# A change to a kernel

A Trainium2 kernel in Tile. Each change is traced through the code before it is run; then its result is given, and at the end why.

## The inputs

From the reference program:

~~~python
D_MODEL = 1024
BATCH = 1
SEQ = 1024
DEPTH = 2
N_MIXERS = 2
EXPAND = 2
D_INNER = EXPAND * D_MODEL
POOL_WINDOWS = (2, 4, 8, 16)
N_POOL_GROUPS = len(POOL_WINDOWS)
POOL_GROUP_DIM = D_INNER // N_POOL_GROUPS
SB_HEADS = 16
SB_QK_DIM = 64
SB_V_DIM = D_INNER // SB_HEADS
SB_QK_WIDTH = SB_HEADS * SB_QK_DIM
Q_BLOCK = 128
RMS_EPS = 1e-6
N_POOL_LAYERS = (DEPTH + 1) // 2
N_SB_LAYERS = DEPTH // 2
kernel_name = "hybrid_pool_stickbreaking_trunk"
_drawn_inputs = setup_inputs
def setup_inputs(seed: int = 0) -> dict:
    key = jax.random.key(seed)
    ks = jax.random.split(key, 10)
    f32 = jnp.float32
    x = jax.random.normal(ks[0], (BATCH, SEQ, D_MODEL), f32)
    norm_g = 1.0 + 0.02 * jax.random.normal(ks[1], (DEPTH, D_MODEL), f32)
    pool_w_in = jax.random.normal(ks[2], (N_POOL_LAYERS, D_MODEL, 2 * D_INNER), f32) * D_MODEL ** -0.5
    pool_w = jax.random.normal(ks[3], (N_POOL_LAYERS, N_POOL_GROUPS, POOL_GROUP_DIM, POOL_GROUP_DIM), f32) * POOL_GROUP_DIM ** -0.5
    pool_scale = 1.0 + 0.02 * jax.random.normal(ks[4], (N_POOL_LAYERS, D_INNER), f32)
    pool_w_out = jax.random.normal(ks[5], (N_POOL_LAYERS, D_INNER, D_MODEL), f32) * D_INNER ** -0.5
    sb_w_in = jax.random.normal(ks[6], (N_SB_LAYERS, D_MODEL, 2 * SB_QK_WIDTH + 2 * D_INNER), f32) * D_MODEL ** -0.5
    sb_w_out = jax.random.normal(ks[7], (N_SB_LAYERS, D_INNER, D_MODEL), f32) * D_INNER ** -0.5
    norm_f = 1.0 + 0.02 * jax.random.normal(ks[8], (D_MODEL,), f32)
    return {"x": x, "norm_g": norm_g, "pool_w_in": pool_w_in, "pool_w": pool_w,
            "pool_scale": pool_scale, "pool_w_out": pool_w_out, "sb_w_in": sb_w_in,
            "sb_w_out": sb_w_out, "norm_f": norm_f}
def setup_inputs(seed=0):
    import zlib
    import numpy as np
    out = dict(_drawn_inputs(seed))
    spreads = {}
    factors = {'norm_g': 3.125, 'pool_scale': 5.804, 'norm_f': 2.996}
    for name, (base, spread) in spreads.items():
        noise = np.random.default_rng([zlib.crc32(name.encode()), seed]).standard_normal(out[name].shape)
        drawn = base * np.exp(spread * noise) if base else spread * noise
        out[name] = __import__('jax').numpy.asarray(drawn.astype(out[name].dtype))
    for name, factor in factors.items():
        out[name] = (out[name] * factor).astype(out[name].dtype)
    return out
~~~

## The kernel

This version passes the check below.

~~~python
import math
from contextlib import ExitStack
import concourse.bass as bass
import concourse.tile as tile
from concourse import mybir
from concourse.masks import make_identity
from concourse._compat import with_exitstack
F32 = mybir.dt.float32
F32R = mybir.dt.float32r
AF = mybir.ActivationFunctionType
ALU = mybir.AluOpType
PSUM = bass.MemoryType.PSUM
P = 128
S = 1024
D = 1024
DI = 2048
NT = S // P
NK = D // P
NH = 16
DK = 64
WINDOWS = (2, 4, 8, 16)
EPS = 1e-6
ZSCALE = 1.0 / math.sqrt(DK)
@with_exitstack
def trunk(ctx, tc, x, g, pw, pg, psc, pwo, sqk, sv, sz, swo, nf, out):
    nc = tc.nc
    act = nc.scalar.activation
    const = ctx.enter_context(tc.tile_pool(name="const", bufs=1))
    resid = ctx.enter_context(tc.tile_pool(name="resid", bufs=1))
    wraw = ctx.enter_context(tc.tile_pool(name="wraw", bufs=2))
    wspl = ctx.enter_context(tc.tile_pool(name="wspl", bufs=5))
    small = ctx.enter_context(tc.tile_pool(name="small", bufs=4))
    ps_d = ctx.enter_context(tc.tile_pool(name="ps_d", bufs=3, space=PSUM))
    ps_q = ctx.enter_context(tc.tile_pool(name="ps_q", bufs=2, space=PSUM))
    ps_t = ctx.enter_context(tc.tile_pool(name="ps_t", bufs=2, space=PSUM))
    ps_o = ctx.enter_context(tc.tile_pool(name="ps_o", bufs=1, space=PSUM))
    h = resid.tile([P, NT, D], F32, name="h")
    uh = resid.tile([P, NK, S], F32R, name="uh")
    ul = resid.tile([P, NK, S], F32R, name="ul")
    xv = x.rearrange("(t p) c -> t p c", p=P)
    for t in range(NT):
        nc.sync.dma_start(h[:, t, :], xv[t])
    g_sb = const.tile([P, 2 * NK], F32, name="g_sb")
    nc.scalar.dma_start(g_sb, g)
    sc_sb = const.tile([P, DI // P], F32, name="sc_sb")
    nc.scalar.dma_start(sc_sb, psc)
    ident = const.tile([P, P], F32, name="ident")
    make_identity(nc, ident)
    mhalf = const.tile([P, 1], F32, name="mhalf")
    nc.gpsimd.memset(mhalf, -0.5)
    ratio = {}
    for w in WINDOWS:
        r = const.tile([P, w - 1], F32, name=f"ratio{w}")
        for j in range(w - 1):
            nc.gpsimd.memset(r[:, j:j + 1], w / (w - 1 - j))
        ratio[w] = r
    def mm3(ps, lh, ll, rh, rl, start, stop):
        nc.tensor.matmul(ps, lhsT=lh, rhs=rh, start=start, stop=False)
        nc.tensor.matmul(ps, lhsT=lh, rhs=rl, start=False, stop=False)
        nc.tensor.matmul(ps, lhsT=ll, rhs=rh, start=False, stop=stop)
    def load_w(*srcs):
        tiles = []
        for src in srcs:
            n = src.shape[-1]
            raw = wraw.tile([P, D], F32, name="w_raw")
            nc.sync.dma_start(raw[:, :n], src)
            for c in range(0, n, 512):
                wh = wspl.tile([P, 512], F32R, name="w_hi")
                wl = wspl.tile([P, 512], F32R, name="w_lo")
                act(wh, raw[:, c:c + 512], AF.Copy)
                nc.vector.tensor_tensor(wl, raw[:, c:c + 512], wh, ALU.subtract)
                tiles.append((wh, wl))
        return tiles
    def rstd_of(t):
        ssq = small.tile([P, 2], F32, name="ssq")
        for n in range(2):
            junk = ps_q.tile([P, 512], F32, name="pq")
            act(junk, h[:, t, n * 512:n * 512 + 512], AF.Square, accum_out=ssq[:, n:n + 1])
        sm = small.tile([P, 1], F32, name="sm")
        nc.vector.tensor_tensor(sm, ssq[:, 0:1], ssq[:, 1:2], ALU.add)
        ms = small.tile([P, 1], F32, name="ms")
        nc.vector.tensor_scalar(ms, sm, 1.0 / D, EPS, ALU.mult, ALU.add)
        rs = small.tile([P, 1], F32, name="rs")
        nc.gpsimd.tensor_tensor(rs, ms, mhalf, ALU.pow)
        return rs
    def normed(t, xt):
        rs = rstd_of(t)
        nc.vector.tensor_scalar_mul(xt, h[:, t, :], rs)
    def transposed(layer, half, xn):
        for k in range(NK):
            tp = ps_t.tile([P, 512], F32, name="pt")
            for j in range(4):
                nc.tensor.transpose(tp[:, j * P:(j + 1) * P], xn[j][:, k * P:(k + 1) * P], ident)
            gc = g_sb[:, layer * NK + k:layer * NK + k + 1]
            cs = slice(half * 512, half * 512 + 512)
            act(uh[:, k, cs], tp, AF.Copy, scale=gc)
            nc.vector.scalar_tensor_tensor(
                ul[:, k, cs], in0=tp, scalar=gc, in1=uh[:, k, cs], op0=ALU.mult, op1=ALU.subtract)
    def proj_ch(w2, half):
        ps = ps_d.tile([P, 512], F32, name="pd")
        cs = slice(half * 512, half * 512 + 512)
        for k in range(NK):
            wh, wl = w2[k // 4]
            ks = slice(k % 4 * P, k % 4 * P + P)
            mm3(ps, wh[:, ks], wl[:, ks], uh[:, k, cs], ul[:, k, cs], k == 0, k == NK - 1)
        return ps
    def gate(w2, half, t):
        ps = proj_ch(w2, half)
        act(t, ps, AF.Sigmoid)
        nc.vector.tensor_tensor(t, ps, t, ALU.mult)
    def out_proj(ys, w4, t):
        for n in range(2):
            po = ps_d.tile([P, 512], F32, name="pd")
            for i, (yh, yl) in enumerate(ys):
                wh, wl = w4[2 * i + n]
                mm3(po, yh, yl, wh, wl, i == 0, i == 1)
            cs = slice(n * 512, n * 512 + 512)
            nc.vector.tensor_tensor(h[:, t, cs], po, h[:, t, cs], ALU.add)
    with tc.tile_pool(name="l0", bufs=2) as l0:
        def xn_tile(t):
            return l0.tile([P, S + 16], F32, name="xb" if t % 2 else "wsum")[:, :D]
        def xb_block(gi, c, w2, pooled):
            w = WINDOWS[gi]
            xb = l0.tile([P, S + 16], F32, name="xb")
            nc.gpsimd.memset(xb[:, S:], 0.0)
            for half in range(2):
                ps = proj_ch(w2, half)
                act(xb[:, half * 512:half * 512 + 512], ps, AF.Copy)
            cur, d = xb, 1
            while d < w:
                nxt = l0.tile([P, S + 16], F32, name="wsum")
                n = S + 16 - 2 * d + 1 if 2 * d < w else S
                n = min(n, S + 16 - d)
                nc.vector.tensor_tensor(nxt[:, :n], cur[:, :n], cur[:, d:d + n], ALU.add)
                cur, d = nxt, 2 * d
            nc.vector.tensor_tensor(cur[:, S - w + 1:S], cur[:, S - w + 1:S], ratio[w], ALU.mult)
            nc.vector.scalar_tensor_tensor(
                cur[:, :S], in0=cur[:, :S], scalar=1.0 / w, in1=xb[:, :S], op0=ALU.mult, op1=ALU.subtract)
            act(pooled[0][:, c, :], cur[:, :S], AF.Copy)
            nc.vector.tensor_tensor(pooled[1][:, c, :], cur[:, :S], pooled[0][:, c, :], ALU.subtract)
        def mixed(gi, o, pooled, t0):
            kb = gi * 4 + o
            (gh, gl), = load_w(pg[kb])
            yh = l0.tile([P, S], F32R, name="y_h", bufs=4)
            yl = l0.tile([P, S], F32R, name="y_l", bufs=4)
            for half in range(2):
                cs = slice(half * 512, half * 512 + 512)
                ps = ps_d.tile([P, 512], F32, name="pd")
                for i in range(4):
                    ks = slice(i * P, (i + 1) * P)
                    mm3(ps, gh[:, ks], gl[:, ks], pooled[0][:, i, cs], pooled[1][:, i, cs], i == 0, i == 3)
                nc.vector.scalar_tensor_tensor(
                    t0[:, cs], in0=ps, scalar=sc_sb[:, kb:kb + 1], in1=t0[:, cs], op0=ALU.mult, op1=ALU.mult)
                act(yh[:, cs], t0[:, cs], AF.Copy)
                nc.vector.tensor_tensor(yl[:, cs], t0[:, cs], yh[:, cs], ALU.subtract)
            return yh, yl
        def y_of(ys, t):
            ts_ = slice(t * P, (t + 1) * P)
            return [(yh[:, ts_], yl[:, ts_]) for yh, yl in ys]
        for half in range(2):
            xn = []
            for t in range(4 * half, 4 * half + 4):
                xn.append(xn_tile(t))
                normed(t, xn[-1])
            transposed(0, half, xn)
        late = None
        for gi in range(len(WINDOWS)):
            pooled = [l0.tile([P, 4, S], F32R, name=f"pooled_{i}", bufs=1) for i in range(2)]
            for c in range(4):
                xb_block(gi, c, load_w(pw[gi * 4 + c]), pooled)
                if late and c == 0:
                    late()
            ys = []
            for o in range(4):
                w2 = load_w(pw[16 + gi * 4 + o])
                t0 = l0.tile([P, S], F32, name="t0")
                for half in range(2):
                    gate(w2, half, t0[:, half * 512:half * 512 + 512])
                if o == 2:
                    late()
                ys.append(mixed(gi, o, pooled, t0))
                if o % 2:
                    def late(ys=ys[-2:], kb=gi * 4 + o - 1, ts_=range(NT)):
                        w4 = load_w(pwo[kb], pwo[kb + 1])
                        for t in ts_:
                            out_proj(y_of(ys, t), w4, t)
        w4 = load_w(pwo[14], pwo[15])
        for half in (1, 0):
            xn = []
            for t in range(4 * half, 4 * half + 4):
                out_proj(y_of(ys[-2:], t), w4, t)
                xn.append(xn_tile(t))
                normed(t, xn[-1])
            transposed(1, half, xn)
    with tc.tile_pool(name="l1", bufs=1) as l1:
        NPAIR = NH // 2
        qk, vt, gt, yt = {}, {}, {}, {}
        def qk_item(head):
            w2 = load_w(sqk[head])
            yield
            for half in (1, 0):
                ps = ps_d.tile([P, 512], F32, name="pd")
                cs = slice(half * 512, half * 512 + 512)
                for k in range(NK):
                    wh, wl = w2[k // 4]
                    ks = slice(k % 4 * P, k % 4 * P + P)
                    mm3(ps, wh[:, ks], wl[:, ks], uh[:, k, cs], ul[:, k, cs], k == 0, k == NK - 1)
                    if k % 2 and k < NK - 1:
                        yield
                q2 = l1.tile([P, 512], F32R, name="q2", bufs=4)
                kh = l1.tile([P, 512], F32R, name="kh", bufs=4)
                kl = l1.tile([P, 512], F32R, name="kl", bufs=4)
                act(kh[64:], ps[64:], AF.Copy)
                nc.vector.tensor_tensor(kl[64:], ps[64:], kh[64:], ALU.subtract)
                act(q2[:64], ps[:64], AF.Copy)
                nc.vector.tensor_tensor(q2[64:], ps[:64], q2[:64], ALU.subtract)
                nc.sync.dma_start(kh[:64].bitcast(F32), kh[64:].bitcast(F32))
                nc.sync.dma_start(kl[:64].bitcast(F32), kl[64:].bitcast(F32))
                qk[head, half] = (q2, kh, kl)
                yield
        def z_item(head):
            w2 = load_w(sz[head])
            yield
            for half in (1, 0):
                ps = ps_d.tile([P, 512], F32, name="pd")
                cs = slice(half * 512, half * 512 + 512)
                for k in range(NK):
                    wh, wl = w2[k // 4]
                    ks = slice(k % 4 * P, k % 4 * P + P)
                    mm3(ps, wh[:, ks], wl[:, ks], uh[:, k, cs], ul[:, k, cs], k == 0, k == NK - 1)
                    if k % 2 and k < NK - 1:
                        yield
                t1 = l1.tile([P, 512], F32, name="t1", bufs=4)
                act(t1, ps, AF.Sigmoid)
                nc.vector.tensor_tensor(t1, ps, t1, ALU.mult)
                gt[head, half] = t1
                yield
        v_w = {}
        def v_item(pr, pieces):
            if pr not in v_w:
                v_w[pr] = load_w(sv[2 * pr], sv[2 * pr + 1])
                yield
            for m in pieces:
                ps = ps_d.tile([P, 512], F32, name="pd")
                for tt in range(2):
                    ts_ = slice((2 * m + tt) * P, (2 * m + tt + 1) * P)
                    pv = ps[:, tt * 256:(tt + 1) * 256]
                    for k in range(NK):
                        wh, wl = v_w[pr][k // 2]
                        ks = slice(k % 2 * 256, k % 2 * 256 + 256)
                        mm3(pv, uh[:, k, ts_], ul[:, k, ts_], wh[:, ks], wl[:, ks], k == 0, k == NK - 1)
                        if k == 3 or (k == 7 and tt == 0):
                            yield
                vh = l1.tile([P, 2, 256], F32R, name="v_h", bufs=6)
                vl = l1.tile([P, 2, 256], F32R, name="v_l", bufs=6)
                pv = ps.rearrange("p (t c) -> p t c", t=2)
                act(vh, pv, AF.Copy)
                nc.vector.tensor_tensor(vl, pv, vh, ALU.subtract)
                vt[pr, m] = (vh, vl)
                yield
        o_w = {}
        def out_item(pr, pieces, last=False):
            if pr not in o_w:
                o_w[pr] = load_w(swo[2 * pr], swo[2 * pr + 1])
                yield
            for m in pieces:
                for tt in range(2):
                    ts_ = slice(tt * P, (tt + 1) * P)
                    ys = [(yt[2 * pr + a, m][0][:, ts_], yt[2 * pr + a, m][1][:, ts_]) for a in range(2)]
                    out_proj(ys, o_w[pr], 2 * m + tt)
                    if last:
                        finish(2 * m + tt)
                    yield
        nfb = []
        ov = out.rearrange("(t p) c -> t p c", p=P)
        def finish(t):
            if not nfb:
                b = wraw.tile([P, D], F32, name="w_raw")
                nc.sync.dma_start(b, nf.broadcast_to([P, D]))
                nfb.append(b)
            rs = rstd_of(t)
            nc.vector.scalar_tensor_tensor(
                h[:, t, :], in0=h[:, t, :], scalar=rs, in1=nfb[0], op0=ALU.mult, op1=ALU.mult)
            nc.sync.dma_start(ov[t], h[:, t, :])
        def groups(p):
            return [range(2 * p, 4), range(4, 8)] if p < 2 else [range(2 * p, 8)]
        class Slot:
            def __init__(self, head, p, gi, ks):
                self.head, self.p, self.gi, self.ks = head, p, gi, ks
                self.first, self.last = gi == 0, gi == len(groups(p)) - 1
                self.a = [None, None]
        carry = {}
        acc = {}
        def scores(s, r):
            i = 2 * s.p + r
            q2 = qk[s.head, i // 4][0]
            _, kh, kl = qk[s.head, s.ks[0] // 4]
            b0 = max(i, s.ks[0])
            n = (s.ks[-1] + 1 - b0) * P
            m = max(n, 256)
            k1 = (s.ks[-1] % 4 + 1) * P
            ql = q2[:, i % 4 * P:i % 4 * P + P]
            ps = ps_q.tile([P, 512], F32, name="pq")
            nc.tensor.matmul(ps[:, :m], lhsT=ql, rhs=kh[:, k1 - m:k1], start=True, stop=False)
            nc.tensor.matmul(ps[:, :m], lhsT=ql, rhs=kl[:, k1 - m:k1], start=False, stop=True)
            pz = ps[:, m - n:m]
            om = l1.tile([P, 513], F32, name="om", bufs=4)
            nc.gpsimd.memset(om[:, 0:1], 1.0)
            act(om[:, 1:1 + n], pz, AF.Sigmoid, scale=-ZSCALE)
            act(pz, pz, AF.Sigmoid, scale=ZSCALE)
            if s.first:
                nc.gpsimd.affine_select(
                    out=om[:, 1:1 + P], in_=om[:, 1:1 + P], pattern=[[1, P]], base=0,
                    channel_multiplier=-1, compare_op=ALU.is_gt, fill=1.0)
            nc.vector.tensor_tensor_scan(
                out=om[:, :1 + n], data0=om[:, :1 + n], data1=om[:, :1 + n],
                initial=1.0 if s.first else carry[r], op0=ALU.mult, op1=ALU.bypass)
            carry[r] = om[:, n:n + 1]
            nc.vector.tensor_tensor(om[:, :n], pz, om[:, :n], ALU.mult)
            if s.first:
                nc.gpsimd.affine_select(
                    out=om[:, :P], in_=om[:, :P], pattern=[[1, P]], base=0,
                    channel_multiplier=-1, compare_op=ALU.is_gt, fill=0.0)
            s.a[r] = (om, b0)
        def turned(s, jp):
            j0 = s.ks[2 * jp]
            tp = ps_t.tile([P, 512], F32, name="pt")
            cut = j0 < s.a[1][1]
            for c, (r, j) in enumerate(((0, j0), (0, j0 + 1), (1, j0 + 1), (1, j0))):
                om, b0 = s.a[r]
                if j >= b0:
                    nc.tensor.transpose(tp[:, c * P:(c + 1) * P], om[:, (j - b0) * P:(j - b0 + 1) * P], ident)
            ah = l1.tile([P, 512], F32R, name="at_h", bufs=3)
            al = l1.tile([P, 512], F32R, name="at_l", bufs=3)
            n = 512
            if cut:
                n = 384
                nc.gpsimd.memset(ah[:, n:].bitcast(F32), 0.0)
                nc.gpsimd.memset(al[:, n:].bitcast(F32), 0.0)
            act(ah[:, :n], tp[:, :n], AF.Copy)
            nc.vector.tensor_tensor(al[:, :n], tp[:, :n], ah[:, :n], ALU.subtract)
            return ah, al
        def weighed(s, jp, ah, al):
            pr, a = divmod(s.head, 2)
            if s.first and jp == 0:
                acc["po"] = ps_o.tile([P, 256], F32, name="po")
            po = acc["po"]
            end = s.last and 2 * jp + 2 == len(s.ks)
            vh, vl = vt[pr, s.ks[2 * jp] // 2]
            vs = slice(a * P, (a + 1) * P)
            def cols(t, j):
                if j:
                    return t[:, P:3 * P]
                return t.rearrange("p (c q) -> p c q", q=P)[:, 0:4:3, :]
            for j in range(2):
                mm3(po, vh[:, j, vs], vl[:, j, vs], cols(ah, j), cols(al, j),
                    s.first and jp == 0 and j == 0, end and j == 1)
            if end:
                t1 = gt[s.head, s.p // 2][:, s.p % 2 * 256:s.p % 2 * 256 + 256]
                nc.vector.tensor_tensor(t1, po, t1, ALU.mult)
                yh = l1.tile([P, 256], F32R, name="y_h", bufs=9)
                yl = l1.tile([P, 256], F32R, name="y_l", bufs=9)
                act(yh, t1, AF.Copy)
                nc.vector.tensor_tensor(yl, t1, yh, ALU.subtract)
                yt[s.head, s.p] = (yh, yl)
        order = []
        for pr in range(NPAIR):
            nxt = pr + 1
            a_list = [(("v", pr, 0), v_item(pr, (1, 0)))]
            if pr:
                a_list += [(("o", pr - 1), out_item(pr - 1, (3, 2, 1, 0)))]
            a_list += [(("q", 2 * pr + 1), qk_item(2 * pr + 1)), (("z", 2 * pr + 1), z_item(2 * pr + 1))]
            b_list = []
            if nxt < NPAIR:
                b_list = [(("q", 2 * nxt), qk_item(2 * nxt)), (("z", 2 * nxt), z_item(2 * nxt)),
                          (("v", nxt, 1), v_item(nxt, (3, 2)))]
            order += [a_list, b_list]
        head0 = [(("q", 0), qk_item(0)), (("z", 0), z_item(0)), (("v", 0, 1), v_item(0, (3, 2)))]
        QUANTA = {"q": 9, "z": 9, "v": 9, "o": 9}
        queue = []
        done = set()
        def dense():
            while queue:
                key, gen = queue[0]
                try:
                    next(gen)
                    return True
                except StopIteration:
                    done.add(key)
                    queue.pop(0)
            return False
        def need(key):
            while key not in done:
                assert queue
                dense()
        queue += head0
        while dense():
            pass
        slots = []
        for head in range(NH):
            ps_ = (3, 2, 1, 0)
            for p in ps_:
                for gi, ks in enumerate(groups(p)):
                    slots.append(Slot(head, p, gi, ks))
        def needs(s):
            pr = s.head // 2
            need(("q", s.head))
            need(("z", s.head))
            need(("v", pr, 1))
            if s.p < 2:
                need(("v", pr, 0))
        per_head = len(slots) // NH
        scores(slots[0], 0)
        scores(slots[0], 1)
        rate = 0
        for n, s in enumerate(slots):
            if n % per_head == 0:
                left = sum(QUANTA[key[0]] for key, _ in queue)
                queue += order[s.head]
                total = left + sum(QUANTA[key[0]] for key, _ in order[s.head])
                rate = total / (per_head * 6)
                due = 0.0
            steps = []
            if n + 1 < len(slots):
                steps += [lambda r=r: scores(slots[n + 1], r) for r in range(2)]
            got = {}
            njp = len(s.ks) // 2
            for jp in range(njp):
                steps.append(lambda jp=jp: got.__setitem__(jp, turned(s, jp)))
            for jp in range(njp):
                steps.append(lambda jp=jp: weighed(s, jp, *got[jp]))
            needs(s)
            for i, step in enumerate(steps):
                if i < 2 and n + 1 < len(slots):
                    need(("q", slots[n + 1].head))
                step()
                due += rate * 6 / len(steps)
                while due >= 1:
                    dense()
                    due -= 1
        while dense():
            pass
        queue += [(("o", NPAIR - 1), out_item(NPAIR - 1, (3, 2, 1, 0), True))]
        while dense():
            pass
def _blocks(w, rows, cols):
    import numpy as np
    K, N = w.shape
    w = w.reshape(K // rows, rows // P, P, N // cols, cols)
    return np.ascontiguousarray(w.transpose(3, 0, 2, 1, 4)).reshape(-1, P, rows // P * cols)
def kernel(x, norm_g, pool_w_in, pool_w, pool_scale, pool_w_out, sb_w_in, sb_w_out, norm_f):
    import numpy as np
    import concourse.bacc as bacc
    from concourse.bass_utils import run_bass_kernel_spmd
    a = {}
    a["x"] = np.ascontiguousarray(x[0, ::-1, :])
    a["g"] = np.ascontiguousarray(norm_g.reshape(2 * NK, P).T)
    a["pw"] = _blocks(pool_w_in[0], D, P)
    a["pg"] = np.concatenate([_blocks(pool_w[0, i], 512, P) for i in range(4)])
    a["psc"] = np.ascontiguousarray(pool_scale[0].reshape(DI // P, P).T)
    a["pwo"] = np.ascontiguousarray(pool_w_out[0].reshape(DI // P, P, D))
    q, k, v, z = np.split(sb_w_in[0], [1024, 2048, 4096], axis=1)
    qk = np.concatenate([q.reshape(D, NH, DK), k.reshape(D, NH, DK)], axis=2).reshape(D, 2048)
    a["sqk"] = _blocks(qk, D, P)
    a["sv"] = _blocks(v, 512, 256)
    a["sz"] = _blocks(z, D, P)
    a["swo"] = np.ascontiguousarray(sb_w_out[0].reshape(DI // P, P, D))
    a["nf"] = np.ascontiguousarray(norm_f.reshape(1, D))
    nc = bacc.Bacc("TRN2", target_bir_lowering=False, num_devices=1, dynamic_dma_scratch_size=1024)
    arrays, args = {}, []
    for name, v_ in a.items():
        arrays[f"in_{name}"] = v_
        args.append(nc.dram_tensor(f"in_{name}", v_.shape, mybir.dt.from_np(v_.dtype), kind="ExternalInput").ap())
    args.append(nc.dram_tensor("out_0", (S, D), F32, kind="ExternalOutput").ap())
    with tile.TileContext(nc) as tc:
        trunk(tc, *args)
    r = run_bass_kernel_spmd(nc, [arrays], core_ids=[0])
    return np.ascontiguousarray(r.results[0]["out_0"][::-1]).reshape(1, S, D)
~~~

## The check

Each version is built for the chip and then run in the instruction-level simulator with its race detector on. The run must end, and the outputs must be finite and agree with the reference within bounds. A version can fail by a data race, a semaphore race, a deadlock, NaN or inf, wrong values, a read of memory that it has not written, or a refusal by the build. The simulator fills memory that was never written with NaN and refuses most reads of bytes that still belong to an earlier tile. Tile gives a tile its slot at its first write; tiles of one tag take their slots in the order in which the code first writes them, while other ready work may be reordered; a deadlock over slots is found when the kernel is built. The race detector takes semaphore waits and drains, with what follows from them, as order. Queue order serves between TensorE's matmuls and transposes, except in the row-tile case below; on another engine it does not order a compute instruction's write after an earlier compute instruction's read, whatever the distance. It also counts as data races, when nothing orders them, two engines on one PSUM bank and 32-partition quadrant, reads included; two matmuls from different row tiles of one tiling mode into one bank and quadrant; and two Pool instructions in which different Q7 cores both read or both write the same 16 partitions, the cores being counted from each operand's start partition. A wait on an engine's compute instruction covers its earlier compute instructions. Most reads of SBUF or PSUM bytes last written under another tensor's name are refused, padding included.

## Change 1, to the kernel above

~~~diff
--- before.py
+++ after.py
@@ -22,7 +22,7 @@
 EPS = 1e-6
 ZSCALE = 1.0 / math.sqrt(DK)
 @with_exitstack
-def trunk(ctx, tc, x, g, pw, pg, psc, pwo, sqk, sv, sz, swo, nf, out):
+def trunk(ctx, tc, x, xt, g, pw, pg, psc, pwo, sqk, sv, sz, swo, nf, out):
     nc = tc.nc
     act = nc.scalar.activation
     const = ctx.enter_context(tc.tile_pool(name="const", bufs=1))
@@ -37,15 +37,14 @@
     h = resid.tile([P, NT, D], F32, name="h")
     uh = resid.tile([P, NK, S], F32R, name="uh")
     ul = resid.tile([P, NK, S], F32R, name="ul")
-    xv = x.rearrange("(t p) c -> t p c", p=P)
-    for t in range(NT):
-        nc.sync.dma_start(h[:, t, :], xv[t])
     g_sb = const.tile([P, 2 * NK], F32, name="g_sb")
     nc.scalar.dma_start(g_sb, g)
     sc_sb = const.tile([P, DI // P], F32, name="sc_sb")
     nc.scalar.dma_start(sc_sb, psc)
     ident = const.tile([P, P], F32, name="ident")
     make_identity(nc, ident)
+    ones = const.tile([P, P], F32, name="ones")
+    nc.gpsimd.memset(ones, 1.0)
     mhalf = const.tile([P, 1], F32, name="mhalf")
     nc.gpsimd.memset(mhalf, -0.5)
     ratio = {}
@@ -71,10 +70,10 @@
                 nc.vector.tensor_tensor(wl, raw[:, c:c + 512], wh, ALU.subtract)
                 tiles.append((wh, wl))
         return tiles
-    def rstd_of(t):
+    def rstd_of(t, pool=ps_q, tag="pq"):
         ssq = small.tile([P, 2], F32, name="ssq")
         for n in range(2):
-            junk = ps_q.tile([P, 512], F32, name="pq")
+            junk = pool.tile([P, 512], F32, name=tag)
             act(junk, h[:, t, n * 512:n * 512 + 512], AF.Square, accum_out=ssq[:, n:n + 1])
         sm = small.tile([P, 1], F32, name="sm")
         nc.vector.tensor_tensor(sm, ssq[:, 0:1], ssq[:, 1:2], ALU.add)
@@ -96,18 +95,14 @@
             act(uh[:, k, cs], tp, AF.Copy, scale=gc)
             nc.vector.scalar_tensor_tensor(
                 ul[:, k, cs], in0=tp, scalar=gc, in1=uh[:, k, cs], op0=ALU.mult, op1=ALU.subtract)
-    def proj_ch(w2, half):
-        ps = ps_d.tile([P, 512], F32, name="pd")
+    def proj_ch(w2, half, pool=None):
+        ps = pool.tile([P, 512], F32, name="pq") if pool else ps_d.tile([P, 512], F32, name="pd")
         cs = slice(half * 512, half * 512 + 512)
         for k in range(NK):
             wh, wl = w2[k // 4]
             ks = slice(k % 4 * P, k % 4 * P + P)
             mm3(ps, wh[:, ks], wl[:, ks], uh[:, k, cs], ul[:, k, cs], k == 0, k == NK - 1)
         return ps
-    def gate(w2, half, t):
-        ps = proj_ch(w2, half)
-        act(t, ps, AF.Sigmoid)
-        nc.vector.tensor_tensor(t, ps, t, ALU.mult)
     def out_proj(ys, w4, t):
         for n in range(2):
             po = ps_d.tile([P, 512], F32, name="pd")
@@ -119,13 +114,48 @@
     with tc.tile_pool(name="l0", bufs=2) as l0:
         def xn_tile(t):
             return l0.tile([P, S + 16], F32, name="xb" if t % 2 else "wsum")[:, :D]
+        rsb = l0.tile([P, S], F32, name="rsb", bufs=1)
+        xv = x.rearrange("(t p) c -> t p c", p=P)
+        def load_ut(half):
+            cs = slice(half * 512, half * 512 + 512)
+            for k in range(0, NK, 2):
+                xs = xn_tile(k // 2)
+                for j in range(2):
+                    kk = k + j
+                    xj = xs[:, j * 512:(j + 1) * 512]
+                    nc.sync.dma_start(xj, xt[kk * P:(kk + 1) * P, cs])
+                    act(uh[:, kk, cs], xj, AF.Copy, scale=g_sb[:, kk:kk + 1])
+                    nc.vector.scalar_tensor_tensor(
+                        ul[:, kk, cs], in0=xj, scalar=g_sb[:, kk:kk + 1], in1=uh[:, kk, cs],
+                        op0=ALU.mult, op1=ALU.subtract)
+        def load_h(half):
+            for t in range(4 * half, 4 * half + 4):
+                nc.sync.dma_start(h[:, t, :], xv[t])
+        def factors(half):
+            ps = ps_t.tile([P, 512], F32, name="pt")
+            for j in range(4):
+                rs = rstd_of(4 * half + j, ps_o, "po")
+                dg = l0.tile([P, P], F32, name="dg")
+                nc.vector.tensor_scalar_mul(dg, ident, rs)
+                nc.tensor.matmul(ps[:, j * P:(j + 1) * P], lhsT=ones, rhs=dg, start=True, stop=True)
+            act(rsb[:, half * 512:half * 512 + 512], ps, AF.Copy)
+        def scaled(dst, ps, half):
+            nc.vector.tensor_tensor(dst, ps, rsb[:, half * 512:half * 512 + 512], ALU.mult)
+        def gate(w2, half, t):
+            ps = proj_ch(w2, half)
+            scaled(t, ps, half)
+            act(ps, t, AF.Sigmoid)
+            nc.vector.tensor_tensor(t, ps, t, ALU.mult)
         def xb_block(gi, c, w2, pooled):
             w = WINDOWS[gi]
             xb = l0.tile([P, S + 16], F32, name="xb")
             nc.gpsimd.memset(xb[:, S:], 0.0)
+            if gi == 0 and c == 0:
+                pss = first
+            else:
+                pss = [proj_ch(w2, half) for half in range(2)]
             for half in range(2):
-                ps = proj_ch(w2, half)
-                act(xb[:, half * 512:half * 512 + 512], ps, AF.Copy)
+                scaled(xb[:, half * 512:half * 512 + 512], pss[half], half)
             cur, d = xb, 1
             while d < w:
                 nxt = l0.tile([P, S + 16], F32, name="wsum")
@@ -157,17 +187,22 @@
         def y_of(ys, t):
             ts_ = slice(t * P, (t + 1) * P)
             return [(yh[:, ts_], yl[:, ts_]) for yh, yl in ys]
-        for half in range(2):
-            xn = []
-            for t in range(4 * half, 4 * half + 4):
-                xn.append(xn_tile(t))
-                normed(t, xn[-1])
-            transposed(0, half, xn)
+        w_first = load_w(pw[0])
+        load_ut(0)
+        first = [proj_ch(w_first, 0, ps_q)]
+        load_ut(1)
+        first.append(proj_ch(w_first, 1, ps_q))
+        w_second = load_w(pw[1])
+        load_h(0)
+        load_h(1)
+        factors(0)
+        factors(1)
         late = None
         for gi in range(len(WINDOWS)):
             pooled = [l0.tile([P, 4, S], F32R, name=f"pooled_{i}", bufs=1) for i in range(2)]
             for c in range(4):
-                xb_block(gi, c, load_w(pw[gi * 4 + c]), pooled)
+                w2 = (w_first, w_second)[c] if gi == 0 and c < 2 else load_w(pw[gi * 4 + c])
+                xb_block(gi, c, w2, pooled)
                 if late and c == 0:
                     late()
             ys = []
@@ -322,6 +357,14 @@
                     out=om[:, :P], in_=om[:, :P], pattern=[[1, P]], base=0,
                     channel_multiplier=-1, compare_op=ALU.is_gt, fill=0.0)
             s.a[r] = (om, b0)
+        ready = []
+        def at_tiles():
+            return (l1.tile([P, 512], F32R, name="at_h", bufs=3), l1.tile([P, 512], F32R, name="at_l", bufs=3))
+        def zeroed():
+            t = at_tiles()
+            for x_ in t:
+                nc.gpsimd.memset(x_[:, 384:].bitcast(F32), 0.0)
+            ready.append(t)
         def turned(s, jp):
             j0 = s.ks[2 * jp]
             tp = ps_t.tile([P, 512], F32, name="pt")
@@ -330,20 +373,15 @@
                 om, b0 = s.a[r]
                 if j >= b0:
                     nc.tensor.transpose(tp[:, c * P:(c + 1) * P], om[:, (j - b0) * P:(j - b0 + 1) * P], ident)
-            ah = l1.tile([P, 512], F32R, name="at_h", bufs=3)
-            al = l1.tile([P, 512], F32R, name="at_l", bufs=3)
-            n = 512
-            if cut:
-                n = 384
-                nc.gpsimd.memset(ah[:, n:].bitcast(F32), 0.0)
-                nc.gpsimd.memset(al[:, n:].bitcast(F32), 0.0)
+            ah, al = ready.pop() if ready else at_tiles()
+            n = 384 if cut else 512
             act(ah[:, :n], tp[:, :n], AF.Copy)
             nc.vector.tensor_tensor(al[:, :n], tp[:, :n], ah[:, :n], ALU.subtract)
             return ah, al
         def weighed(s, jp, ah, al):
             pr, a = divmod(s.head, 2)
             if s.first and jp == 0:
-                acc["po"] = ps_o.tile([P, 256], F32, name="po")
+                acc["po"] = ps_o.tile([P, 512], F32, name="po")[:, :256]
             po = acc["po"]
             end = s.last and 2 * jp + 2 == len(s.ks)
             vh, vl = vt[pr, s.ks[2 * jp] // 2]
@@ -410,6 +448,7 @@
             if s.p < 2:
                 need(("v", pr, 0))
         per_head = len(slots) // NH
+        pending = []
         scores(slots[0], 0)
         scores(slots[0], 1)
         rate = 0
@@ -423,13 +462,12 @@
             steps = []
             if n + 1 < len(slots):
                 steps += [lambda r=r: scores(slots[n + 1], r) for r in range(2)]
-            got = {}
-            njp = len(s.ks) // 2
-            for jp in range(njp):
-                steps.append(lambda jp=jp: got.__setitem__(jp, turned(s, jp)))
-            for jp in range(njp):
-                steps.append(lambda jp=jp: weighed(s, jp, *got[jp]))
+            for jp in range(len(s.ks) // 2):
+                steps.append(lambda jp=jp: pending.append((s, jp, *turned(s, jp))))
+                steps.append(lambda: len(pending) > 1 and weighed(*pending.pop(0)))
             needs(s)
+            if s.first:
+                zeroed()
             for i, step in enumerate(steps):
                 if i < 2 and n + 1 < len(slots):
                     need(("q", slots[n + 1].head))
@@ -438,6 +476,7 @@
                 while due >= 1:
                     dense()
                     due -= 1
+        weighed(*pending.pop())
         while dense():
             pass
         queue += [(("o", NPAIR - 1), out_item(NPAIR - 1, (3, 2, 1, 0), True))]
@@ -454,6 +493,7 @@
     from concourse.bass_utils import run_bass_kernel_spmd
     a = {}
     a["x"] = np.ascontiguousarray(x[0, ::-1, :])
+    a["xt"] = np.ascontiguousarray(x[0, ::-1, :].T)
     a["g"] = np.ascontiguousarray(norm_g.reshape(2 * NK, P).T)
     a["pw"] = _blocks(pool_w_in[0], D, P)
     a["pg"] = np.concatenate([_blocks(pool_w[0, i], 512, P) for i in range(4)])
~~~

### Trace

1. Hunks in order.
 - `trunk` gains `xt`; the early `h` loads go.
 - const gains `ones` [128,128].
 - `rstd_of` gains `pool, tag`; `proj_ch` gains `pool` (tag pq in `ps_q`); the old `gate` is removed.
 - l0 gains `rsb` [128,1024] bufs=1, `dg` bufs=2, and `load_ut`, `load_h`, `factors`, `scaled`, a new `gate`.
 - `xb_block` takes `first` for block 0. The prologue is rewritten around `w_first` and `w_second`.
 - l1: `zeroed`/`ready` supply the cut `at` tiles; `po` becomes [P,512] sliced to 256; `weighed` runs one step late through `pending`.
 - Host: `a["xt"]`.

2. Names and argument order. The dict order is x, xt, g, pw, …, which matches `trunk(ctx, tc, x, xt, g, …)`. `xt` is `x[0, ::-1, :].T`, shape [1024 channels, 1024 positions]. `xt[kk * P:(kk + 1) * P, cs]` is [128,512], equal to `xj`. `normed(t, xt)` shadows the name only inside itself. `first` is read but never assigned in `xb_block`, so the closure holds; `proj_ch` and `gate` are called only inside l0 now.

3. Does moving the norm behind the projection keep the mathematics? `uh` becomes round(x·g[channel]) and `ul` the remainder, with `g_sb` column kk, which is layer 0's. The row factor rs depends on position, the projection's free axis. `factors` computes ones.T @ diag(rs): column q of every output row is rs[q], so `rsb[:, s]` equals rs[s] on every partition. For half 1, j=3: `rstd_of(7)` lands in columns 384..511 of the tile, copied to `rsb[:, 896:1024]`. The product `scaled` is therefore the old result. `gate` forms t, sigmoid(t) into `ps`, then ps·t: SiLU as before.

4. Operands. `scaled` has one PSUM input and one SBUF input. `act(ps, t, AF.Sigmoid)` writes fp32 into PSUM, which the Trainium skill allows ScalarE. Matmul `ones`/`dg` are both fp32, output 128 columns in one bank. Four `start=True` groups share a bank: the PSUM page says a new start clears bits over the whole bank but not data; each group is a single matmul, so nothing is lost. GpSimd touches only SBUF.

5. PSUM slots in the prologue. The pools hold 3+2+2+1 = 8 banks. `first` takes both pq slots until `xb_block(0, 0)`. Is pq requested in between? `factors` passes `ps_o, "po"`, so the junk tiles go through the one po bank, each released after its Square. `ps` in `factors` uses pt, 2 slots. The next pq user is `normed` for layer 1, well after `scaled` has read `first`. No slot cycle arises: `rsb` needs `h` DMAs, ssq, pow, dg, matmul, copy, none of which needs pq or pd.

6. Weight slots. `w_first` takes 2 of 5 w_hi slots, `w_second` 2 more. `load_w(pw[2])` wants two: one free, and `w_first`'s come back when the two projections end, which come earlier in code. `xb_block` with c=1 uses two pd of three, both read by `scaled`.

7. First writes in l0. `xn_tile(k // 2)` gives wsum, xb, wsum, xb for k=0,2,4,6; each 512 half is written by DMA before its ACT and DVE reads. The xs tile's 16-column tail is unread. `xb[:, S:]` is still memset and `xb[:, :S]` written by two `scaled` calls. `h` is written by `load_h` before `rstd_of` and `out_proj`. `dg` reads `ident` and `rs`, both written earlier. Tile tracks these, including the rewrite of `uh` by `transposed(1, …)` after all layer-0 projections.

8. SBUF bytes per partition. Resid 3·32768 = 98304; wraw 8192; wspl 20480; const 64+64+512+512+32+32+32+32+64 = 1344; small 4·4·32 = 512. Base 128832.
 - l0: xb 8320, wsum 8320, t0 8192, y 32768, pooled 32768, rsb 4096, dg 1024 = 95488; total 224320.
 - l1: om 4·2080 = 8320; q2/kh/kl 24576; t1 8192; v 24576; at 12288; y 18432 = 96384; total 225216.
 The active size is 229376; with `dynamic_dma_scratch_size=1024` the room is 228352 if that value sets the carveout. The former l1 total, 224704, already exceeds 208 KiB = 212992 and passed, which fits the small carveout. The new peak is 512 bytes higher with about 3 KiB left.

9. Does a zeroed tile always meet the cut? `zeroed()` runs if `s.first`. Then ks[0] = 2p, `s.a[1][1]` = 2p+1, so `cut` holds at jp=0. For later jp, or gi=1 (ks[0]=4 with p<2), b0 ≤ j0, so no cut. The first `turned` of that slot pops `ready`, and none runs between. Columns 384:512 of both tiles are zero, 0:384 are written by ACT and DVE; nothing is unwritten. Non-cut tiles get all 512 columns.

10. `at` slots. At a slot's start `pending` holds one pair; `zeroed` makes 2; `turned` uses it; `weighed` of the old one frees it; next `turned` makes 2 again. Three slots suffice. Lambdas read `s` and `n` within their own iteration.

11. Accumulation order under the delay. `weighed` calls remain in sequence. For head 0, p=3: (s0,0) is appended, one pending, no work. Slot p=2: append jp=0, then weighed(s0,0), which ends and evacuates `po`; then jp=1 appended, weighed(p=2, jp=0) allocates a new `po`. For p=1 the second group keeps `acc["po"]`. The final pop finishes head 15, p=0, before the last out items. The [P,512] tile sliced to 256 keeps the same operand shape and bank.

12. Does any consumer overtake the delayed result? `yt[2pr-1, 0]` is now produced in the fourth step of head 2pr's first slot. `out_item(pr-1)` follows nine v quanta and takes piece 0 last, so no missing key. Before that step, at most about 5 quanta run.

13. Could `v_item(pr, (1, 0))` starve on v_h while a weighed is pending? If its fifth quantum comes first, six tiles are in use by name: pair pr-1's four and pair pr's (3,2). The pending step reads only `vt[pr-1, 3]` (ks 4..7, jp=1, 6//2=3). Tiles 2, 1, 0 have had their last readers in code already, so slots are obtainable. Even a wait would leave the pending matmuls ready, as their `at` tiles and `po` do not depend on v_h.

14. y_h has 9: the delay moves new y tiles later relative to out pieces, which eases that tag. t1 with 4: `z_item(2pr+1)` is last in the a-list, after the delayed read of `gt[2pr-1, 0]`. om, q2, kh, kl are not read by `weighed`.

15. Races. New or moved cross-engine pairs (such as PE to DVE to ACT to DVE on `ps` in `gate`; Pool memset, ACT/DVE writes, PE reads on `at`) are all on pool tiles, which Tile tracks. Pool instructions all start at partition 0, so each core keeps its own 16 partitions.

16. Weighing. No fault survives. The riskiest access is the matmul's read of columns 384..511 of a cut tile, closed by `if s.first: zeroed()` pairing exactly with `cut` at jp=0; next is the SBUF peak, with its 512-byte growth. The forecast is that the version passes.

Verdict before the run: it passes the check (chance of passing: 87 in 100).

### Result

The version passed the check.

## Why change 1 passed

A near version deadlocked:

~~~text
DeadlockException: Deadlock detected!
Tile xb_464 (needed by I-465, InstMemset from kernel.py::152) is waiting for a slot of tag 'xb' (without tag= or offset=, a tile's tag is its name) of pool 'l0' (bufs=2); all of that tag's slots are held by xb_384, xb_394.
Tile pq_268 (needed by I-269, InstActivation from kernel.py::77) is waiting for a slot of tag 'pq' (without tag= or offset=, a tile's tag is its name) of pool 'ps_q' (bufs=2); all of that tag's slots are held by pq_170, pq_223.
[cut]
~~~

From that version to this one:

~~~diff
--- before.py
+++ after.py
@@ -71,8 +71,8 @@
                 tiles.append((wh, wl))
         return tiles
-    def rstd_of(t):
+    def rstd_of(t, pool=ps_q, tag="pq"):
         ssq = small.tile([P, 2], F32, name="ssq")
         for n in range(2):
-            junk = ps_q.tile([P, 512], F32, name="pq")
+            junk = pool.tile([P, 512], F32, name=tag)
             act(junk, h[:, t, n * 512:n * 512 + 512], AF.Square, accum_out=ssq[:, n:n + 1])
         sm = small.tile([P, 1], F32, name="sm")
@@ -135,5 +135,5 @@
             ps = ps_t.tile([P, 512], F32, name="pt")
             for j in range(4):
-                rs = rstd_of(4 * half + j)
+                rs = rstd_of(4 * half + j, ps_o, "po")
                 dg = l0.tile([P, P], F32, name="dg")
                 nc.vector.tensor_scalar_mul(dg, ident, rs)
@@ -382,5 +382,5 @@
             pr, a = divmod(s.head, 2)
             if s.first and jp == 0:
-                acc["po"] = ps_o.tile([P, 256], F32, name="po")
+                acc["po"] = ps_o.tile([P, 512], F32, name="po")[:, :256]
             po = acc["po"]
             end = s.last and 2 * jp + 2 == len(s.ks)
~~~

The likeliest break was slot allocation in the prologue. `first` holds both `ps_q` slots (`bufs=2`) until `scaled` reads them. `scaled` needs `rsb`, which `factors` builds from `rstd_of`.

Here `rstd_of(4 * half + j, ps_o, "po")` puts each Square's scratch output in tag `po`. That slot is free: its other user, `weighed`, comes only in the second layer. Each junk tile has a single writer and no reader, so the one slot cycles, `rsb` completes and `scaled` frees both `pq` slots.

The near version called `rstd_of(4 * half + j)`, so junk was a `pq` tile. Its message says `pq_268`, needed by the activation I-269, waits while `pq_170` and `pq_223` hold every slot; those two are the two tiles of `first`, since the code requests no other `pq` tile before that one. This closes a cycle: junk needs a `pq` slot, the slot needs `scaled`, `scaled` needs `rsb`, and `rsb` needs junk. The wait of `xb_464` is likely downstream: `xb_384` and `xb_394` would be the first two pooled blocks, stuck behind the missing `rsb`.

The deciding rule, that a tile waits while live tiles hold all `bufs` slots of its tag, comes from the message. The build found the cycle, so no program existed.

On a chip. No chip run of this version is shown, and a pass in the simulator leaves that open.

The trace in hindsight. Step 5 decided it, asking whether `pq` is requested between `first` and `scaled` and closing on `ps_o, "po"`.

Step 12 is false in "nine v quanta": `v_item(pr, (1, 0))` finds `v_w[pr]` loaded and yields 4 times per piece, so 8. Its "at most about 5 quanta" leaves out the one that `needs(s)` runs before the steps, which makes 6, still fewer than 8. Step 13 is false in "fifth quantum": without the load yield, the first `v_h` tile is made in the fourth. Neither changes its conclusion: piece 0 still comes last in `out_item`, and the pending step still reads only `vt[pr-1, 3]`.

Step 8 rested on a guess that `dynamic_dma_scratch_size=1024` sets the carveout; the pass settles that the space fits. It also settles the slot questions of steps 10 and 13, since a deadlock over slots is found at the build.

To carry over. When a change keeps PSUM tiles alive across a new prologue, list every later request for that tag made before their release, including scratch outputs inside helpers with a default pool, and check that the release does not depend on one of them.
